# A change to a kernel

A Trainium2 kernel in raw Bass. Each change is traced through the code before it is run; then its result is given, and at the end why.

## The inputs

From the reference program:

~~~python
D_MODEL = 1024
BATCH = 1
SEQ = 512
DEPTH = 2
DEC_BATCH = 1
DEC_SEQ = 32
PAST_LEN = 256
CHUNK = 64
HEAD_DIM = 64
H_A = 8
H_B = 4
H_C = 16
D_A = H_A * HEAD_DIM
D_B = H_B * 2 * HEAD_DIM
D_C = H_C * HEAD_DIM
IN_AB = 3 * D_A + 3 * D_B
IN_C = 3 * D_C + H_C
A_LEFT_CHUNKS = 8
A_PAST = A_LEFT_CHUNKS * CHUNK
A_BAND = A_PAST + CHUNK
REL_CLIP = 128
D_FF = 2816
N_SUB = 3
MACARON_W = 0.5
Q_BLOCK = 128
EPS = 1e-6
NEG_INF = -1e30
FORGET_BIAS_INIT = 3.0
ATTN_SCALE = HEAD_DIM ** -0.5
kernel_name = 'hybrid_chunk_stream_encoder_step'
_drawn_inputs = setup_inputs
def setup_inputs(seed: int = 0) -> dict:
    key = jax.random.key(seed)
    ks = jax.random.split(key, 32)
    n_even = (DEPTH + 1) // 2
    n_odd = DEPTH // 2
    a_win = min(A_PAST, PAST_LEN)
    def nrm(k, shape, s):
        return jax.random.normal(k, shape, jnp.float32) * s
    return {
        'x_prompt': nrm(ks[0], (BATCH, SEQ, D_MODEL), 1.0),
        'x_sample': nrm(ks[1], (DEC_BATCH, DEC_SEQ, D_MODEL), 1.0),
        'c_prompt': nrm(ks[2], (BATCH, D_MODEL), 1.0),
        'c_sample': nrm(ks[3], (DEC_BATCH, D_MODEL), 1.0),
        'cache_a_k': nrm(ks[4], (n_even, DEC_BATCH, a_win, H_A, HEAD_DIM), 1.0),
        'cache_a_v': nrm(ks[5], (n_even, DEC_BATCH, a_win, H_A, HEAD_DIM), 1.0),
        'cache_b_k': nrm(ks[6], (n_even, DEC_BATCH, PAST_LEN, H_B, 2 * HEAD_DIM), 1.0),
        'cache_b_v': nrm(ks[7], (n_even, DEC_BATCH, PAST_LEN, H_B, 2 * HEAD_DIM), 1.0),
        'cache_c_k': nrm(ks[8], (n_odd, DEC_BATCH, PAST_LEN, H_C, HEAD_DIM), 1.0),
        'cache_c_v': nrm(ks[9], (n_odd, DEC_BATCH, PAST_LEN, H_C, HEAD_DIM), 1.0),
        'cache_c_logf': jax.nn.log_sigmoid(FORGET_BIAS_INIT + nrm(ks[10], (n_odd, DEC_BATCH, PAST_LEN, H_C), 1.0)),
        'w_ada': nrm(ks[11], (DEPTH, D_MODEL, 3 * N_SUB * D_MODEL), 0.1 * D_MODEL ** -0.5),
        'b_ada': nrm(ks[12], (DEPTH, 3 * N_SUB * D_MODEL), 0.02),
        'norm_pre': 1.0 + nrm(ks[13], (DEPTH, N_SUB, D_MODEL), 0.05),
        'norm_post': 1.0 + nrm(ks[14], (DEPTH, N_SUB, D_MODEL), 0.05),
        'ffn_w_gate': nrm(ks[15], (DEPTH, 2, D_MODEL, D_FF), D_MODEL ** -0.5),
        'ffn_w_up': nrm(ks[16], (DEPTH, 2, D_MODEL, D_FF), D_MODEL ** -0.5),
        'ffn_w_down': nrm(ks[17], (DEPTH, 2, D_FF, D_MODEL), D_FF ** -0.5),
        'w_in_ab': nrm(ks[18], (n_even, D_MODEL, IN_AB), D_MODEL ** -0.5),
        'w_out_ab': nrm(ks[19], (n_even, D_A + D_B, D_MODEL), (D_A + D_B) ** -0.5),
        'relpos_a': nrm(ks[20], (n_even, H_A, 2 * REL_CLIP + 1), 0.2),
        'lambda_b': nrm(ks[21], (n_even, 4, HEAD_DIM), 0.1),
        'subln_b': 1.0 + nrm(ks[22], (n_even, 2 * HEAD_DIM), 0.05),
        'w_in_c': nrm(ks[23], (n_odd, D_MODEL, IN_C), D_MODEL ** -0.5),
        'b_f': FORGET_BIAS_INIT + nrm(ks[24], (n_odd, H_C), 0.5),
        'w_out_c': nrm(ks[25], (n_odd, D_C, D_MODEL), D_C ** -0.5),
    }
def setup_inputs(seed=0):
    import zlib
    import numpy as np
    out = dict(_drawn_inputs(seed))
    spreads = {}
    factors = {'relpos_a': 2.927}
    for name, (base, spread) in spreads.items():
        noise = np.random.default_rng([zlib.crc32(name.encode()), seed]).standard_normal(out[name].shape)
        drawn = base * np.exp(spread * noise) if base else spread * noise
        out[name] = __import__('jax').numpy.asarray(drawn.astype(out[name].dtype))
    for name, factor in factors.items():
        out[name] = (out[name] * factor).astype(out[name].dtype)
    return out
~~~

## The kernel

This version passes the check below. Parts that the changes do not touch are left out, as marked.

~~~python
from contextlib import ExitStack
import numpy as np
import concourse.bass as bass
from concourse import mybir
F32 = mybir.dt.float32
F32R = mybir.dt.float32r
I32 = mybir.dt.int32
ALU = mybir.AluOpType
ACT = mybir.ActivationFunctionType
AX = mybir.AxisListType
P = 128
DM = 1024
KT = DM // P
SEQ, DEC, PAST = 512, 32, 256
TOK = SEQ + DEC
# ... lines 16 to 18 left out
QT = SEQ // P
# ... lines 20 to 23 left out
NSUB = 6
# ... lines 25 to 136 left out
    for j, kind in enumerate(KIND):
# ... lines 138 to 178 left out
def program(nc, ins, outs):
    (x_prompt, x_sample, c_prompt, c_sample, ca_k, ca_v, cb_k, cb_v, cc_k, cc_v, cc_logf,
     w_ada, b_ada, norm_pre, norm_post, ffn_wg, ffn_wu, ffn_wd, w_in_ab, w_out_ab, relpos,
     lambda_b, subln_b, w_in_c, b_f, w_out_c) = ins
    (y_p, y_s, pa_k, pa_v, pb_k, pb_v, pc_k, pc_v, pc_lf, sa_k, sa_v, sb_k, sb_v, sc_k, sc_v, sc_lf) = outs
    ws = plan()
    U = ws.units
    def colblocks(w):
        return w.rearrange("(k p) (f n) -> f p k n", p=P, n=P)
    ada_d = [w_ada[l].rearrange("(u k p) (c n) -> c u p k n", p=P, n=JOB, k=2) for l in range(2)]
    gate_d = {j: colblocks(ffn_wg[j // 3, (j % 3) // 2]) for j in (0, 2, 3, 5)}
    up_d = {j: colblocks(ffn_wu[j // 3, (j % 3) // 2]) for j in (0, 2, 3, 5)}
    down_d = {j: colblocks(ffn_wd[j // 3, (j % 3) // 2]) for j in (0, 2, 3, 5)}
    inab_d = colblocks(w_in_ab[0])
    outab_d = colblocks(w_out_ab[0])
    inc_d = colblocks(w_in_c[0][:, 0:3 * DM])
    wfl_d = w_in_c[0][:, 3 * DM:3 * DM + 16].rearrange("(k p) n -> p k n", p=P)
# ... lines 196 to 202 stand in the diff
    def tokcols(prompt, sample):
        p = prompt.rearrange("(t q) (f n) -> f q t n", q=P, n=P)
        s = sample.rearrange("q (f n) -> f q n", n=P)
        return p, s
    def flat(a):
        return a[0, 0].rearrange("t h d -> t (h d)")
    kv_out = {"a": (tokcols(flat(pa_k), flat(sa_k)), tokcols(flat(pa_v), flat(sa_v))),
              "b": (tokcols(flat(pb_k), flat(sb_k)), tokcols(flat(pb_v), flat(sb_v))),
              "c": (tokcols(flat(pc_k), flat(sc_k)), tokcols(flat(pc_v), flat(sc_v)))}
    cache_in = {n: [flat(a).rearrange("(t q) (f n) -> f q t n", q=P, n=P) for a in kv]
                for n, kv in (("a", (ca_k, ca_v)), ("b", (cb_k, cb_v)), ("c", (cc_k, cc_v)))}
    with ExitStack() as ctx:
        def sem(name):
            return ctx.enter_context(nc.semaphore(name))
# ... lines 217 to 221 left out
        def sb(name, shape, dt=F32):
            t = sb_at(name, shape, dt, cursor[0])
            cursor[0] += (size(shape) + 31) // 32 * 32
            return t
# ... lines 226 to 251 left out
        causal = sb("causal", [P, P])
        eps = sb("eps", [P, 1])
        zero = sb("zero", [P, 1])
        warm = sb("warm", [P, 2 * NSUB])
        silu_c = sb("silu_c", [P, KT, 2])
        norms = sb("norms", [P, 2, NSUB, KT])
        ada_b = sb("ada_b", [P, 2, 9 * KT])
        co_scale = sb("co_scale", [P, 2, KT, 2])
        co_shift = sb("co_shift", [P, 2, KT, 2])
        co_gate = sb("co_gate", [P, 2, KT, 2])
        co_tmp = sb("co_tmp", [P, JB, 2])
        neg_max = sb("neg_max", [P, 10])
        row_sum = sb("row_sum", [P, 10])
        row_inv = sb("row_inv", [P, 10])
        neg_slope = sb("neg_slope", [P, 4])
# ... lines 267 to 273 stand in the diff
        act_lo = sb("act_lo", [P, FT, TOK], F32R)
        end = cursor[0]
        assert end <= nc.sbuf_usable_end, (end, nc.sbuf_usable_end)
        slot_hi = {("r", i): w_hi[:, i] for i in range(NREG)}
        slot_lo = {("r", i): w_lo[:, i] for i in range(NREG)}
        def slots(kind, n, at, cols=P):
            for i in range(n):
                hl = sb_at(f"{kind}_slot{i}", [P, 2, KT, cols], F32R, at + i * size([1, 2, KT, cols]))
                slot_hi[kind, i], slot_lo[kind, i] = hl[:, 0], hl[:, 1]
            return at + n * size([1, 2, KT, cols])
        assert slots("l", 2, lo_at) <= lo_at + size([1, KT, TOK])
        assert slots("x", 3, union + size([1, FT + 10, TOK])) <= end
        slots("e", 3, union + 2 * size([1, KT, TOK]))
        slot_hi["f", 0], slot_lo["f", 0] = f_hl[:, 0], f_hl[:, 1]
        def first_half(a, f):
# ... lines 289 to 324 left out
        ck_nat = sb("ck_nat", [P, 2, 2, P])
        cv_nat = sb("cv_nat", [P, 2, 2, P])
        ckT = sb("ckT", [P, 2, PAST])
        probs = sb("probs", [P, PSLOTS, SEQ])
        probsT = sb("probsT", [P, 2, QT, P])
        o_nat = sb("o_nat", [P, 2, P])
        inv_t = sb("inv_t", [P, 2, P])
        mixer_top = cursor[0]
        rel_bias = sb("rel_bias", [P, 8, 2 * P])
        dist = sb("dist", [P, SEQ])
        b_nat = sb("b_nat", [P, 4, QT + 1, P])
        assert cursor[0] <= nc.sbuf_usable_end, (cursor[0], end)
        dist_i = sb_at("dist_i", [P, SEQ], I32, mixer_top + 8 * 1024 + 2048)
        cursor[0] = mixer_top
        dk_b = sb("dk_b", [P, 2, 2, SEQ + PAST + DEC])
# ... lines 340 to 346 stand in the diff
        z_t = sb_at("z_t", [16, TOK], F32, mixer_top)
        e_t = sb_at("e_t", [16, TOK], F32, mixer_top + 2176)
        u_t = sb_at("u_t", [16, TOK], F32, mixer_top + 2 * 2176)
        l_t = sb_at("l_t", [16, TOK], F32, mixer_top + 3 * 2176)
        ones16 = sb_at("ones16", [16, TOK], F32, mixer_top + 4 * 2176)
        lin = ctx.enter_context(nc.psum_tensor("lin", [P, 4, 512], F32))
        ps_s = ctx.enter_context(nc.psum_tensor("ps_s", [P, 2, 512], F32))
        ps_t = ctx.enter_context(nc.psum_tensor("ps_t", [P, 512], F32))
        ps_o = ctx.enter_context(nc.psum_tensor("ps_o", [P, 512], F32))
        def pair(a):
            return lin[:, 2 * a:2 * a + 2, 0:HALF]
        def bank(b):
            return lin[:, b, 0:HALF]
        def half(a):
            return slice(a * HALF, (a + 1) * HALF)
        def groups(a):
            return ((0, slice(0, HALF)),) if a == 0 else ((0, slice(HALF, SEQ)), (1, slice(SEQ, TOK)))
# ... lines 364 to 445 left out
        inv_out = sem("inv_out")
        inv_spread = sem("inv_spread")
        o_hi_done = sem("o_hi_done")
        o_lo_done = sem("o_lo_done")
        b_sq_done = sem("b_sq_done")
        b_std = sem("b_std")
        b_inv = sem("b_inv")
        b_scaled = sem("b_scaled")
        rel_done = sem("rel_done")
        rel_dram = sem("rel_dram")
        rel_spread = sem("rel_spread")
        rel_loaded = sem("rel_loaded")
        lam_landed = sem("lam_landed")
        lam_done = sem("lam_done")
# ... lines 460 to 467 stand in the diff
        nat_a = sem("nat_a")
        nat_ps = sem("nat_ps")
        nat_v = sem("nat_v")
        stored = sem("stored")
        block = ctx.enter_context(nc.Block())
        def mixer_counts(kind):
            c = [dict(s=0, tr=0, pv=0, ot=0, inv=0, comb=0) for _ in range(10)]
            for st in range(9):
                n = dict(c[st])
                k = who(kind, st - 1)
                if st >= 1:
                    n["s"] += 10
                    n["tr"] += 5 if k == "b" else 10
                    n["pv"] += 5
# ... lines 482 to 494 left out
        class Stage:
            def __init__(self, kind, st):
# ... lines 497 to 504 left out
                self.order = [(t, hh) for t in (3, 2, 1, 0, QT) for hh in (0, 1)]
# ... lines 506 to 509 left out
            def tile_of(self, p_off):
                p = self.st + p_off
                return p // 2 if self.kind == "ab" else p
            def unit(self, k):
                return U["q", self.j, self.st, k]
        def stages(emit, kind, after_first=None):
# ... lines 516 to 546 left out
        def keys(t):
            return (t + 1) * P if t < QT else PAST + DEC
# ... lines 549 to 593 left out
        def _(sp):
# ... lines 595 to 634 left out
            for j, kind in enumerate(KIND):
                if kind == "ffn":
                    for f in range(FT):
# ... lines 638 to 642 left out
                        if j == 0 and f == 3:
                            sp.wait_ge(rel_dram, 32)
                            sp.dma_start(rel_scratch[:, :, :], rel_rows.rearrange("h (o n) -> h o n", o=1)
                                         .broadcast_to([8, P, 384])).then_inc(rel_spread, 16)
# ... lines 647 to 650 left out
                else:
                    if kind == "c":
                        load(("f", j), wfl_d, 16)
                    for st in range(8):
# ... lines 655 to 659 left out
                        if kind == "ab" and st == 0:
                            sp.wait_ge(rel_spread, 16)
                            sp.wait_ge(unit_done, ws.after(("d", 0, 7, 2)))
                            for hd in range(8):
                                src = bass.AP(rel_scratch.tensor, 384 * P * hd + P - 1, [[384 - 1, P], [1, 2 * P]])
                                sp.dma_start(rel_bias[:, hd, :], src).then_inc(rel_loaded, 16)
# ... lines 666 to 668 left out
            for n, (a, t) in enumerate(nat_order):
                c = slice(a * SEQ, a * SEQ + DM // 2)
# ... lines 671 to 680 left out
        def _(pool):
# ... lines 682 to 685 left out
            nc.gpsimd.memset(eps[:], EPS).then_inc(pool_const, 1)
            nc.gpsimd.memset(zero[:], 0.0).then_inc(pool_const, 1)
            nc.gpsimd.memset(sel[:], 0.0).then_inc(pool_const, 1)
            for h in range(4):
                nc.gpsimd.memset(neg_slope[:, h:h + 1], -(2.0 ** (-8.0 * (h + 1) / 4))).then_inc(pool_const, 1)
            pool.wait_ge(pool_const, 10)
            nc.gpsimd.affine_select(out=ident[:], in_=ident[:], compare_op=ALU.not_equal, fill=1.0, base=0,
                                    pattern=[[-1, P]], channel_multiplier=1).then_inc(pool_const, 1)
            nc.gpsimd.affine_select(out=causal[:], in_=causal[:], compare_op=ALU.is_ge, fill=NEG, base=0,
                                    pattern=[[-1, P]], channel_multiplier=1).then_inc(pool_const, 1)
            for g in range(2):
                pool.wait_ge(pool_const, 12 + g)
                nc.gpsimd.memset(sel[HD * g:HD * g + HD, g:g + 1], 1.0).then_inc(pool_const, 1)
            pool.wait_ge(pool_const, 14)
            pool.dma_start(lam_in[:].rearrange("p a d -> p (a d)"),
# ... lines 701 to 706 stand in the diff
                pool.wait_ge(y_done, n + 1)
                if m == 0:
                    nc.gpsimd.tensor_tensor(total, xs, ys, ALU.mult).then_inc(xy_added, 1)
                    return
                pool.wait_ge(xy_added, n - 1)
                q, b = slot_before(j, a, m)
                if q in APART[KIND[j]]:
                    pool.wait_ge(mean_done, 2 + 2 * j + b + 1)
                product = nc.gpsimd.tensor_tensor(xy[:, half(n % 2)], xs, ys, ALU.mult)
                if m in APART[KIND[j]]:
                    product.then_inc(xy_added, 1)
                    return
                product.then_inc(xy_done, 1)
                xy_n[0] += 1
                pool.wait_ge(xy_done, xy_n[0])
                pool.wait_ge(xy_added, n)
                nc.gpsimd.tensor_tensor(total, total, xy[:, half(n % 2)], ALU.add).then_inc(xy_added, 1)
            xy_n = [0]
            def norm_y(j, a, tiles):
                pool.wait_ge(rstd_done, 2 * j + a + 1)
                for m in tiles:
                    pool.wait_ge(y_done, last_before(j, m, a) + 1)
                    nc.gpsimd.tensor_tensor(y[:, m, half(a)], y[:, m, half(a)], rstd[:, a, :], ALU.mult)\
                        .then_inc(y_norm_p, 1)
            def add_x(j, a, tiles):
                for m in tiles:
                    pool.wait_ge(y_norm_p, y_norms(j, a, m)[0])
                    nc.gpsimd.tensor_tensor(x[:, m, half(a)], x[:, m, half(a)], y[:, m, half(a)], ALU.add)\
# ... lines 735 to 764 left out
                norm_y(j, 0, range(6, KT))
                add_x(j, 0, (6,))
                cross(j, 5, 1)
                add_x(j, 0, (7,))
                cross(j, 6, 1)
                cross(j, 7, 1)
                norm_y(j, 1, range(2, KT))
                add_x(j, 1, (6, 7))
            def kv(st):
                if st.st < 8:
                    n = who(st.kind, st.st)
                    pool.wait_ge(pv_done, st.at("pv"))
                    settle(pool)
                    pool.dma_start(ck_nat[:, st.new], cache_in[n][0][st.tile_of(0)]).then_inc(cache_k[st.new], 16)
                    pool.dma_start(cv_nat[:, st.new], cache_in[n][1][st.tile_of(0)]).then_inc(cache_v[st.new], 16)
# ... lines 780 to 797 stand in the diff
                if kind == "ffn":
                    if j + 1 < NSUB:
                        ffn_end(j)
                    else:
                        last_end(j)
                    continue
                pool.wait_ge(unit_done, ws.after(("d", j - 1, 7, 2)))
                if kind == "ab":
                    nc.gpsimd.iota(dist_i[:], pattern=[[-1, SEQ]], base=SEQ - P, channel_multiplier=1)\
# ... lines 807 to 813 stand in the diff
                    pool.dma_start(pc_lf[0, 0].rearrange("(t q) h -> q t h", q=P), lf_nat[:, 0:QT, :]).then_inc(lf_stored, 16)
                    pool.dma_start(sc_lf[0, 0], lf_nat[0:DEC, QT, :]).then_inc(lf_stored, 16)
                mixer_end(j)
        @block.tensor
        def _(pe):
            steps = [0]
            def out_part(j, m, k):
                u = U["o", j, m]
                if k == 0:
                    pe.wait_ge(lo_done, u["idx"] + 1)
                w_h, w_l = slot_hi[u["hl"]], slot_lo[u["hl"]]
                for n, (w, mv) in enumerate(((w_h, o_hi), (w_h, o_lo), (w_l, o_hi))):
                    for a in (0, 1):
                        i = nc.tensor.matmul(bank(2 * m + a), w[:, k, :], mv[:, k, half(a)],
                                             start=k == 0 and n == 0, stop=k == KT - 1 and n == 2)
# ... lines 829 to 922 left out
            def spread(j, a, n):
# ... lines 924 to 929 left out
                for g in range(NG):
                    m = nc.tensor.matmul(root_bank(j, a, n)[:, g * GT:(g + 1) * GT],
                                         ident[:, 32 * g:32 * g + 1].broadcast_to([P, P]), root[:, a, n - 1, :],
# ... lines 933 to 938 left out
            def head_bank(j, kind, a, i, name):
# ... lines 940 to 955 left out
                elif k is None:
                    pe.wait_ge(fl_done, 1)
# ... lines 958 to 1053 left out
            def stage(st):
# ... lines 1055 to 1075 left out
                def turn(i):
# ... lines 1077 to 1092 left out
                    else:
                        pe.wait_ge(cache_k[new], 16 * (st.same_new + 1))
                        nc.tensor.transpose(ps_t[0:DEC, 0:P], kT[:, new, SEQ:TOK], ident[:])
                        nc.tensor.transpose(ps_t[0:DEC, P:2 * P], vT[:, SEQ:TOK], ident[:])
# ... lines 1097 to 1101 left out
                def scores(j):
                    t, hh = order[j]
                    par, r = st.par, rows(order[j][0])
                    hs = slice(HD * hh, HD * hh + HD)
                    q0 = t * P if t < QT else SEQ
# ... lines 1107 to 1119 left out
                    else:
                        out = score_bank(j, t)
                        nc.tensor.matmul(out[:, 0:PAST], lhs, ckT[hs, par, :], start=True, stop=True)
                        m = nc.tensor.matmul(out[:, PAST:PAST + DEC], lhs, kT[hs, par, SEQ:TOK],
                                             start=True, stop=True)
                    m.then_inc(s_ps, 1)
                def transpose_probs(j, q):
# ... lines 1127 to 1138 left out
                    else:
# ... lines 1140 to 1142 left out
                        m = nc.tensor.transpose(ps_t[0:DEC, 2 * P:2 * P + DEC], probs[0:DEC, slot, PAST:PAST + DEC],
                                                ident[0:DEC, 0:DEC])
                    m.then_inc(tr_ps, 1)
                def values(j, q):
                    t, hh = order[j]
# ... lines 1148 to 1171 left out
                def pair_values(n):
# ... lines 1173 to 1179 left out
                    for b in range(blocks):
                        for hh in (0, 1):
                            hs = slice(HD * hh, HD * hh + HD)
                            if t < QT:
                                lhs, rhs = v_nat[:, par, b, hs], probsT[:, hh, b, :]
                            elif b < 2:
                                lhs, rhs = cv_nat[:, par, b, hs], probsT[:, hh, b, 0:DEC]
                            else:
                                lhs, rhs = v_nat[0:DEC, par, QT, hs], probsT[0:DEC, hh, b, 0:DEC]
                            m = nc.tensor.matmul(ps_o[hs, c], lhs, rhs, start=b == 0, stop=b == blocks - 1)
                    m.then_inc(pv_done, 1)
                def turn_normed(hd, out, out_dec):
                    pe.wait_ge(b_scaled, hd + 1)
                    if hd == 0:
                        pe.wait_ge(kv_evac, evs)
                    else:
                        pe.wait_ge(o_lo_done, 20 + 2 * hd)
                    for t in range(QT):
                        m = nc.tensor.transpose(out[:, t * P:(t + 1) * P], b_nat[:, hd, t, :], ident[:])
                    m.then_inc(ot_ps, 1)
                    nc.tensor.transpose(out_dec, b_nat[0:DEC, hd, QT, :], ident[0:DEC, 0:DEC]).then_inc(ot_ps, 1)
                if st.st == 0:
# ... lines 1202 to 1208 stand in the diff
                    for i in range(3):
                        turn(i)
                    return
                for s in range(STEPS + 2):
                    if st.new is not None and s < LIN_STEPS:
                        lin_chunk(s, 0)
                        lin_chunk(s, 1)
                    if st.st == 8:
                        for m, k in OUT_PART[st.kind].get(s, ()):
                            if k == 0:
                                pe.wait_ge(kv_evac, evs)
                            if k == OUT_LAST[st.kind]:
                                pe.wait_ge(o_lo_done, st.at("ot"))
                            if k > OUT_LAST[st.kind]:
# ... lines 1223 to 1242 left out
            for j, kind in enumerate(KIND):
# ... lines 1244 to 1249 left out
                else:
                    def turn_forget():
                        pe.wait_ge(fl_done, FL_DECAY)
                        for t in range(QT + 1):
                            m = nc.tensor.transpose(ps_s[0:rows(t), 0, 16 * t:16 * t + 16],
                                                    logf[:, t * P:t * P + rows(t)], ident[0:16, 0:16])
                        m.then_inc(fl_ps, 1)
                        for t in range(QT + 1):
                            t0 = t * P if t < QT else SEQ + PAST
                            m = nc.tensor.transpose(ps_s[0:rows(t), 1, 16 * t:16 * t + 16],
                                                    decay[:, t0:t0 + rows(t)], ident[0:16, 0:16])
# ... lines 1261 to 1282 left out
        def _(act):
# ... lines 1284 to 1327 left out
            def std_out(j, a):
# ... lines 1329 to 1331 left out
                nc.scalar.activation(root[:, a, 0, :], stat(0), ACT.Sqrt, bias=eps[:, 0:1]).then_inc(std_done, 1)
# ... lines 1333 to 1335 left out
            def std_x(j, a):
                act.wait_ge(var_done, 2 + 2 * j + a + 1)
                nc.scalar.activation(root[:, a, 1, :], mean_c[:, a, :], ACT.Sqrt, bias=eps[:, 0:1]).then_inc(std_done, 1)
# ... lines 1339 to 1366 left out
            def load_table(n, func):
                nc.scalar.activation(warm[:, n:n + 1], eps[:, 0:1], func)
# ... lines 1369 to 1479 left out
            def project_mixer(j, kind):
# ... lines 1481 to 1484 left out
                load_table(2 * j + 1, ACT.Sqrt)
# ... lines 1486 to 1492 left out
            def project_ffn(j):
                names = [("d", j, m, c) for m, c in down_units()]
                load_table(2 * j + 1, ACT.Sqrt)
# ... lines 1496 to 1523 left out
            for a in (0, 1):
                act.wait_ge(var_done, a + 1)
                nc.scalar.activation(root[:, a, 1, :], mean_c[:, a, :], ACT.Sqrt, bias=eps[:, 0:1]).then_inc(std_done, 1)
            hidden(0, 0, range(0, 4))
            split(("g", 0, 0))
            rows_of(2)
            rows_of(3)
            def first_stage(st, evac, empty_turn):
                j = st.j
                for k in range(3):
                    evac(k, 0)
                hidden(j, 1, range(KT))
                if st.kind == "c":
                    forget_act()
                for k in range(3):
                    evac(k, 1)
                split(("q", j, 1, 0))
                for i in range(3):
                    empty_turn(i)
# ... lines 1543 to 1549 stand in the diff
                plan_t = tr_plan(st)
                def evac(k, a=None):
                    halves = (0, 1) if a is None else (a,)
                    act.wait_ge(unit_done, ws.count[("q", st.j, st.st, k), halves[-1]])
                    dst = (kT[:, st.new, :], vT[:], qT[:, st.new, :])[k]
                    src = pair((0, 1, 0)[k]) if a is None else bank((0, 2, 3)[k])
                    nc.scalar.activation(two(dst) if a is None else dst[:, half(a)], src, ACT.Copy,
                                         scale=HD ** -0.5 if k == 2 else 1.0).then_inc(kv_evac, 1)
                def empty_turn(i):
                    n = plan_t.index((i, "turn"))
                    act.wait_ge(tr_ps, st.at("tr") + n + 1)
                    if i < 2:
                        if i == 0:
                            act.wait_ge(kv_stored[st.new], 64 * st.same_new)
                        dst = (v_nat if i else k_nat)[:, st.new, 0:QT, :].rearrange("p t n -> p (t n)")
# ... lines 1565 to 1595 left out
                def out_hi(q):
# ... lines 1597 to 1599 left out
                    nc.scalar.activation(o_hi[:, st.tile_of(-1), t * P:t * P + r], o_nat[:, q % 2, 0:r], ACT.Copy)\
                        .then_inc(o_hi_done, 1)
                def b_square(q):
                    t = order[2 * q][0]
                    r = rows(t)
                    act.wait_ge(o_read, st.at("pv") + q + 1)
                    act.wait_ge(b_sq_done, 5 * st.tile_of(-1) + q)
                    nc.scalar.activation(o_nat[0:r, 0, :], b_nat[0:r, st.tile_of(-1), t, :], ACT.Square,
                                         accum_out=b_sq[0:r, st.tile_of(-1), t:t + 1]).then_inc(b_sq_done, 1)
                if st.st == 0:
                    first_stage(st, evac, empty_turn)
                    return
                lag = 3 if att == "b" else 2
                if st.kind == "ab" and st.st == 7:
                    b_root(0, 3)
                for s in range(STEPS + 2):
# ... lines 1616 to 1622 stand in the diff
                        if s in (4, 8, 12):
                            evac(s // 4 - 1)
                        if s == 12 and att != "b":
                            empty_turn(2)
                    if st.st == 8 and s in (3, 6):
                        split(("o", st.j, s // 3))
                    if st.st == 8 and s == 11:
                        act.wait_ge(s_ps, st.at("s") + 10)
                        split(("o", st.j, 3))
                    j = s - lag - 2
                    if att != "b" and 0 <= j < 10 and j % 2:
                        out_hi(j // 2)
                    j = s - lag - 1
                    if att != "b" and 0 <= j < 10 and j % 2:
                        inv_copy(j // 2)
# ... lines 1638 to 1648 left out
            def b_root(h0, h1):
# ... lines 1650 to 1652 left out
                nc.scalar.activation(heads, heads, ACT.Sqrt, scale=1.0 / P, bias=eps[:, 0:1]).then_inc(b_std, 1)
            def normed_hi(hd, src, src_dec):
                act.wait_ge(ot_ps, 2 * hd + 1)
                nc.scalar.activation(o_hi[:, 4 + hd, 0:SEQ], src, ACT.Copy).then_inc(o_hi_done, 1)
                act.wait_ge(ot_ps, 2 * hd + 2)
                nc.scalar.activation(o_hi[:, 4 + hd, SEQ:TOK], src_dec, ACT.Copy).then_inc(o_hi_done, 1)
# ... lines 1659 to 1680 left out
        def _(dve):
            def split(name):
# ... lines 1683 to 1685 left out
                nc.vector.tensor_tensor(w_all(w_l, u["tiles"]), raw_all(u, w_l),
                                        w_all(w_h, u["tiles"]).bitcast(F32), ALU.subtract).then_inc(lo_done, 1)
            halves_split = [0]
            def half_split(u, part):
# ... lines 1690 to 1695 left out
                i = nc.vector.tensor_tensor(slot_lo[u["hl"]][:, t, :], raw[:, u["slot"], t, :],
                                            slot_hi[u["hl"]][:, t, :].bitcast(F32), ALU.subtract)
# ... lines 1698 to 1704 left out
            def accumulate(n, k):
# ... lines 1706 to 1711 left out
                for r in range(4):
                    kt, g = 2 * k + r // 2, r % 2
                    if kt == 0:
                        i = nc.vector.tensor_scalar(acc[:, g, :], w[:, 0, :], silu_c[:, 0, g:g + 1], None, ALU.mult)
                    else:
                        dve.wait_ge(acc_step, 16 * nth + 4 * k + r - 1)
                        i = nc.vector.scalar_tensor_tensor(acc[:, g, :], w[:, r // 2, :], silu_c[:, kt, g:g + 1],
                                                           acc[:, g, :], ALU.mult, ALU.add)
# ... lines 1720 to 1722 left out
            def fold(nth):
                dve.wait_ge(acc_step, 16 * nth + 16)
                step(nc.vector.tensor_tensor(acc[0:HD, 0, :], acc[0:HD, 0, :], acc[HD:P, 0, :], ALU.add))
                nc.vector.tensor_tensor(acc[HD:P, 0, :], acc[0:HD, 1, :], acc[HD:P, 1, :], ALU.add).then_inc(acc_folded, 1)
            def coefs(n):
# ... lines 1728 to 1730 left out
                def spread(a):
                    return a.rearrange("p (k o) -> p k o", o=1).broadcast_to([P, JB, 2])
# ... lines 1733 to 1735 left out
                if kind == 0:
                    nc.vector.tensor_tensor(co_shift[:, par, tiles, :], src, bias, ALU.add).then_inc(job_coef, 1)
                    return
                step(nc.vector.tensor_tensor(co_tmp[:], src, bias, ALU.add))
                gain = spread(norms[:, kind - 1, j, tiles])
                if kind == 1:
                    nc.vector.scalar_tensor_tensor(co_scale[:, par, tiles, :], co_tmp[:], 1.0, gain, ALU.add, ALU.mult)\
# ... lines 1743 to 1745 left out
                step(nc.vector.scalar_tensor_tensor(g, co_tmp[:], 1.0, gain, ALU.add, ALU.mult))
                if KIND[j] == "ffn":
                    nc.vector.tensor_scalar(g, g, 0.5, None, ALU.mult).then_inc(job_coef, 1)
                else:
                    dve.sem_inc(job_coef, 1)
            def add_squares(j, m, a):
# ... lines 1752 to 1756 left out
                nc.vector.tensor_tensor(total, total, square_slot(n - 2 * KT * j)[:, kinds, :], ALU.add)\
                    .then_inc(sq_added, 1)
            def invert(count, a, n):
                dve.wait_ge(std_done, count)
                nc.vector.reciprocal(root[:, a, n, :], root[:, a, n, :]).then_inc(root_done, 1)
# ... lines 1762 to 1766 left out
            def new_mean(j, a):
                r, q, mx = root[:, a, 0, :], q_c[:, a, :], mean_c[:, a, :]
                dve.wait_ge(root_done, rstd_at(j, a, 1))
                var(nc.vector.tensor_tensor(q, stat(1), r, ALU.mult))
                var(nc.vector.scalar_tensor_tensor(q, stat(2), 2.0, q, ALU.mult, ALU.add))
                var(nc.vector.tensor_tensor(q, q, r, ALU.mult))
                var(nc.vector.tensor_tensor(q, q, mx, ALU.add))
                nc.vector.tensor_scalar(mx, q, 0.0, None, ALU.max).then_inc(var_done, 1)
            def renew(j, a, m):
# ... lines 1776 to 1778 left out
                if m in NORM_V[j - 1]:
                    if m == 0:
                        dve.wait_ge(rstd_done, 2 * (j - 1) + a + 1)
                    nc.vector.tensor_tensor(y[:, m, half(a)], y[:, m, half(a)], root_bank(j - 1, a, 1), ALU.mult)\
# ... lines 1783 to 1786 left out
                nc.vector.tensor_tensor(x[:, m, half(a)], x[:, m, half(a)], y[:, m, half(a)], ALU.add)\
                    .then_inc(x_done_v, 1)
            def scale(j, a, m):
# ... lines 1790 to 1801 left out
                for g, c in groups(a):
                    k = nc.vector.scalar_tensor_tensor(pre[:, m, c], x[:, m, c], co_scale[:, j % 2, m, g:g + 1],
                                                       root_bank(j - 1, a, 2)[:, c.start - a * HALF:c.stop - a * HALF],
                                                       ALU.mult, ALU.mult)
                k.then_inc(pre_done, 1)
            def low(j, a, m):
                dve.wait_ge(h_hi_done, 2 * KT * j + KT * a + m + 1)
                for g, c in groups(a):
                    k = nc.vector.scalar_tensor_tensor(h_lo[:, m, c], pre[:, m, c], co_shift[:, j % 2, m, g:g + 1],
                                                       h_hi[:, m, c].bitcast(F32), ALU.add, ALU.subtract)
# ... lines 1812 to 1828 left out
            def product(j, i):
# ... lines 1830 to 1833 left out
                nc.vector.tensor_tensor(hidden_work(i), hidden_work(i), gate_out(i, True), ALU.mult).then_inc(prod_done, 1)
            def act_low(j, i):
# ... lines 1836 to 1840 left out
                nc.vector.tensor_tensor(act_lo[:, f, c], work[:, f % 2, c], act_hi[:, f, c].bitcast(F32), ALU.subtract)\
# ... lines 1842 to 2006 left out
            nc.vector.tensor_reduce(sel4[:], ident[:].rearrange("p (g c) -> p c g", c=32)[:, 0:2, :], AX.X, ALU.add)\
                .then_inc(sel4_done, 1)
            dve.wait_ge(vec_const, 2)
            for m in range(KT + 1):
                if m < KT:
                    dve.wait_ge(xt_ps, m + 1)
                    nc.vector.tensor_copy(x[:, m, 0:SEQ], lin[:, 2 * (m % 2), :])
                    nc.vector.tensor_copy(x[:, m, SEQ:TOK], lin[:, 2 * (m % 2) + 1, 0:DEC]).then_inc(x_copied, 1)
                if m > 1:
# ... lines 2016 to 2018 left out
                    nc.vector.tensor_tensor(sums[:, :, 0, :], sums[:, :, 0, :], two(work[:, (m - 1) % 2, :]), ALU.add)\
# ... lines 2020 to 2022 left out
            nc.vector.tensor_tensor(lam_p, lam_in[:, 0:4:2, :], lam_in[:, 1:4:2, :], ALU.mult).then_inc(lam_done, 1)
            dve.wait_ge(lam_done, 1)
            nc.vector.tensor_reduce(lam[:, 0:2], lam_p, AX.X, ALU.add).then_inc(lam_done, 1)
# ... lines 2026 to 2029 left out
            step(nc.vector.tensor_tensor(lam[:, 4:5], lam[:, 3:4], lam[:, 2:3], ALU.subtract))
            step(nc.vector.tensor_scalar(lam[:, 7:8], lam[:, 4:5], -LAM_INIT, None, ALU.add))
            step(nc.vector.tensor_scalar(sub_g[:], sub_g[:], 1.0 - LAM_INIT, None, ALU.mult))
            dve.wait_ge(rel_dram, 16)
            nc.vector.tensor_copy(rel_rev[:, P - 1:3 * P], rel_in[:, ::-1]).then_inc(rel_done, 1)
            nc.vector.tensor_copy(rel_rev[:, 0:P - 1], rel_in[:, 2 * REL:2 * REL + 1].broadcast_to([8, P - 1]))\
# ... lines 2036 to 2054 left out
            def first_stage(st):
# ... lines 2056 to 2058 left out
                else:
# ... lines 2060 to 2065 left out
                    step(nc.vector.scalar_tensor_tensor(dist[:], dist[:], -1.0, dist[:], ALU.mult, ALU.max))
                    step(nc.vector.memset(dist[0:HD, SEQ - HD:SEQ], 1e35))
# ... lines 2068 to 2070 left out
            def stage(st):
                order, att = st.order, st.att
                lag = 3 if att == "b" else 2
                def add_bias(j):
                    t, hh = order[j]
# ... lines 2076 to 2082 left out
                    if att == "a":
                        hd = 2 * st.tile_of(-1) + hh
                        near = 2 * P if 0 < t < QT else P if t == 0 else P + DEC
                        if n > near:
                            nc.vector.tensor_scalar(dst[:, 0:n - near], src[:, 0:n - near], rel_bias[0:r, hd, 0:1],
                                                    None, ALU.add)
                        lo = 0 if t else P
                        i = nc.vector.tensor_tensor(dst[:, n - near:n], src[:, n - near:n],
                                                    rel_bias[0:r, hd, lo:lo + near], ALU.add)
                    elif att == "b":
                        d0 = SEQ - P - (t * P if t < QT else PAST)
                        i = nc.vector.scalar_tensor_tensor(dst[:, 0:n], dist[0:r, d0:d0 + n],
                                                           neg_slope[0:r, bass.ds(st.tile_of(-1), 1)],
                                                           src[:, 0:n], ALU.mult, ALU.add)
                    else:
                        hd = 2 * st.tile_of(-1) + hh
                        k0 = 0 if t < QT else SEQ
                        if j == 0:
                            dve.wait_ge(dk_in[st.par], 32 * (st.same_att - 3))
                        i = nc.vector.scalar_tensor_tensor(dst[:, 0:n], src[:, 0:n], dqT[0:r, t, bass.ds(hd, 1)],
                                                           dk_b[0:r, st.par, hh, k0:k0 + n], ALU.add, ALU.subtract)
                    i.then_inc(s_added, 1)
                    dve.wait_ge(s_added, st.at("s") + j + 1)
                    if att == "c":
                        nc.vector.tensor_tensor(dst[:, n - r:n], dst[:, n - r:n], causal[0:r, 0:r], ALU.add)\
# ... lines 2108 to 2111 left out
                def invert(j):
                    r = rows(order[j][0])
                    dve.wait_ge(exp_done, st.at("s") + j + 1)
                    nc.vector.reciprocal(row_inv[0:r, j:j + 1], row_sum[0:r, j:j + 1]).then_inc(inv_done, 1)
# ... lines 2116 to 2120 left out
                    nc.vector.tensor_copy(inv_wide[0:r, n % 2, :].rearrange("p (h d) -> p h d", h=2),
                                          pair.broadcast_to([r, 2, HD])).then_inc(inv_spread, 1)
                def combine(q):
# ... lines 2124 to 2127 left out
                    nc.vector.tensor_scalar(probs[0:r, b, 0:n], probs[0:r, b, 0:n], row_inv[0:r, 2 * q + 1:2 * q + 2],
                                            lam[0:r, 7:8], ALU.mult, ALU.mult).then_inc(comb_half, 1)
                    dve.wait_ge(comb_half, st.at("comb") + q + 1)
                    nc.vector.scalar_tensor_tensor(probs[0:r, a, 0:n], probs[0:r, a, 0:n], row_inv[0:r, 2 * q:2 * q + 1],
                                                   probs[0:r, b, 0:n], ALU.mult, ALU.add).then_inc(comb_done, 1)
                def take(q):
                    t = order[2 * q][0]
                    r = rows(t)
                    if att == "b":
                        dve.wait_ge(pv_done, st.at("pv") + q + 1)
                        nc.vector.tensor_copy(b_nat[0:r, st.tile_of(-1), t, :], ps_o[0:r, (q % 2) * P:(q % 2) * P + P])\
# ... lines 2139 to 2141 left out
                    nc.vector.tensor_tensor(o_nat[:, q % 2, 0:r], ps_o[:, (q % 2) * P:(q % 2) * P + r],
                                            inv_t[:, q % 2, 0:r], ALU.mult).then_inc(o_read, 1)
                def out_lo(q):
# ... lines 2145 to 2148 left out
                    nc.vector.tensor_tensor(o_lo[:, st.tile_of(-1), c], o_nat[:, q % 2, 0:r],
                                            o_hi[:, st.tile_of(-1), c].bitcast(F32), ALU.subtract).then_inc(o_lo_done, 1)
# ... lines 2151 to 2180 left out
            def b_inverse(h0, h1):
                heads = b_sq[:, h0:h1, :].rearrange("p h t -> p (h t)")
                dve.wait_ge(b_std, 1 + h0 // 3)
                nc.vector.reciprocal(heads, heads).then_inc(b_inv, 1)
                dve.wait_ge(b_inv, 2 + h0 // 3)
            def b_scale(hd, t):
                r = rows(t)
                i = nc.vector.scalar_tensor_tensor(b_nat[0:r, hd, t, :], b_nat[0:r, hd, t, :], b_sq[0:r, hd, t:t + 1],
                                                   sub_g[0:r, :], ALU.mult, ALU.mult)
                if t == QT:
                    i.then_inc(b_scaled, 1)
            def normed_lo(hd, src, src_dec):
                dve.wait_ge(o_hi_done, 20 + 2 * hd + 1)
                nc.vector.tensor_tensor(o_lo[:, 4 + hd, 0:SEQ], src, o_hi[:, 4 + hd, 0:SEQ].bitcast(F32),
                                        ALU.subtract).then_inc(o_lo_done, 1)
                dve.wait_ge(o_hi_done, 20 + 2 * hd + 2)
                nc.vector.tensor_tensor(o_lo[:, 4 + hd, SEQ:TOK], src_dec, o_hi[:, 4 + hd, SEQ:TOK].bitcast(F32),
                                        ALU.subtract).then_inc(o_lo_done, 1)
            def forget_gate():
                count = [0]
                def fl(ins, wait=True):
                    count[0] += 1
                    ins.then_inc(fl_done, 1)
# ... lines 2204 to 2210 stand in the diff
                logits(0)
# ... lines 2212 to 2226 stand in the diff
                                                ALU.mult, ALU.add), False)
                dve.wait_ge(fl_ps, 1)
                fl(nc.vector.tensor_tensor_scan(decay[:, SEQ:SEQ + PAST], ones16[:, 0:PAST], ps_s[0:16, 0, 0:PAST], 0.0,
                                                ALU.mult, ALU.add))
                fl(nc.vector.tensor_copy(l_t[:, 0:1], decay[:, SEQ + PAST - 1:SEQ + PAST]))
                fl(nc.vector.tensor_scalar(decay[:, SEQ:SEQ + PAST], decay[:, SEQ:SEQ + PAST], l_t[:, 0:1], None,
                                           ALU.subtract))
                assert count[0] == FL_DECAY
            for j, kind in enumerate(KIND):
                if kind == "ffn":
                    gate_up(j)
                    project_ffn(j)
                    continue
                stages(stage, kind)
# ... lines 2241 to 2251 left out
_INS = ["x_prompt", "x_sample", "c_prompt", "c_sample", "cache_a_k", "cache_a_v", "cache_b_k", "cache_b_v",
        "cache_c_k", "cache_c_v", "cache_c_logf", "w_ada", "b_ada", "norm_pre", "norm_post", "ffn_w_gate",
        "ffn_w_up", "ffn_w_down", "w_in_ab", "w_out_ab", "relpos_a", "lambda_b", "subln_b", "w_in_c", "b_f",
        "w_out_c"]
_OUTS = [(1, SEQ, DM), (1, DEC, DM),
         (1, 1, SEQ, 8, HD), (1, 1, SEQ, 8, HD), (1, 1, SEQ, 4, 2 * HD), (1, 1, SEQ, 4, 2 * HD),
         (1, 1, SEQ, 16, HD), (1, 1, SEQ, 16, HD), (1, 1, SEQ, 16),
         (1, 1, DEC, 8, HD), (1, 1, DEC, 8, HD), (1, 1, DEC, 4, 2 * HD), (1, 1, DEC, 4, 2 * HD),
         (1, 1, DEC, 16, HD), (1, 1, DEC, 16, HD), (1, 1, DEC, 16)]
def kernel(**inputs):
# ... lines 2262 to 2265 left out
    for name in _INS:
        a = np.ascontiguousarray(inputs[name])
        arrays[f"in_{name}"] = a
        ins.append(nc.dram_tensor(f"in_{name}", a.shape, mybir.dt.from_np(a.dtype), kind="ExternalInput").ap())
    outs = [nc.dram_tensor(f"out_{i}", shape, F32, kind="ExternalOutput").ap() for i, shape in enumerate(_OUTS)]
# ... lines 2271 to 2273 left out
~~~

## The check

Each version is built for the chip and then run in the instruction-level simulator with its race detector on. The run must end, and the outputs must be finite and agree with the reference within bounds. A version can fail by a data race, a semaphore race, a deadlock, NaN or inf, wrong values, a read of memory that it has not written, or a refusal by the build. The simulator fills memory that was never written with NaN and refuses most reads of bytes that still belong to an earlier tile. The race detector takes semaphore waits and drains, with what follows from them, as order. Queue order serves between TensorE's matmuls and transposes, except in the row-tile case below; on another engine it does not order a compute instruction's write after an earlier compute instruction's read, whatever the distance. It also counts as data races, when nothing orders them, two engines on one PSUM bank and 32-partition quadrant, reads included; two matmuls from different row tiles of one tiling mode into one bank and quadrant; and two Pool instructions in which different Q7 cores both read or both write the same 16 partitions, the cores being counted from each operand's start partition. A wait on an engine's compute instruction covers its earlier compute instructions. Most reads of SBUF or PSUM bytes last written under another tensor's name are refused, padding included.

## Change 1, to the kernel above

~~~diff
--- before.py
+++ after.py
@@ -196,7 +196,6 @@
     outc_d = colblocks(w_out_c[0])
     rel_rows = nc.dram_tensor("rel_rows", (8, 384), F32, kind="Internal").ap()
     rel_scratch = nc.dram_tensor("rel_scratch", (8, P, 384), F32, kind="Internal").ap()
-    dec_scratch = nc.dram_tensor("decay_scratch", (16, SEQ + PAST + DEC), F32, kind="Internal").ap()
     def job_d(n, u):
         layer, job = divmod(n, NJOB // 2)
         return ada_d[layer][job, u]
@@ -267,7 +266,7 @@
         lam = sb("lam", [P, 8])
         sub_g = sb("sub_g", [P, P])
         b_sq = sb("b_sq", [P, 4, QT + 1])
-        b_warm = sb("b_warm", [P, 1])
+        bf_col = sb("bf_col", [16, 1])
         f_hl = sb("f_hl", [P, 2, KT, 16], F32R)
         union = cursor[0]
         act_hi = sb("act_hi", [P, FT, TOK], F32R)
@@ -340,7 +339,6 @@
         dqT = sb("dqT", [P, QT + 1, 16])
         lf_nat = sb("lf_nat", [P, QT + 1, 16])
         clf_nat = sb("clf_nat", [P, 2, 16])
-        bf_col = sb("bf_col", [16, 1])
         logf = sb("logf", [16, TOK])
         decay = sb("decay", [16, SEQ + PAST + DEC])
         assert cursor[0] <= nc.sbuf_usable_end, (cursor[0], end)
@@ -460,8 +458,8 @@
         fl_done = sem("fl_done")
         fl_act = sem("fl_act")
         fl_in = sem("fl_in")
+        bf_in = sem("bf_in")
         fl_ps = sem("fl_ps")
-        fl_dram = sem("fl_dram")
         dk_in = [sem(f"dk_in{k}") for k in range(2)]
         masked = sem("masked")
         settled = sem("settled")
@@ -701,6 +699,7 @@
                            lambda_b[0].rearrange("(o a) d -> o (a d)", o=1).broadcast_to([P, 4 * HD])).then_inc(lam_landed, 16)
             pool.dma_start(sub_g[:], subln_b[0:1, :].broadcast_to([P, P])).then_inc(lam_landed, 16)
             pool.dma_start(rel_in[:], relpos[0]).then_inc(rel_dram, 16)
+            pool.dma_start(bf_col[:], b_f.rearrange("a h -> h a")).then_inc(bf_in, 16)
             def cross(j, m, a):
                 n = last_before(j, m, a)
                 xs, ys, total = x[:, m, half(a)], y[:, m, half(a)], sums[:, a, 2, :]
@@ -780,18 +779,16 @@
                     if n == "c":
                         if st.st == 0:
                             pool.wait_ge(fl_done, FL_DECAY)
-                            pool.dma_start(dec_scratch[:, :], decay[:]).then_inc(fl_dram, 16)
-                            pool.wait_ge(fl_dram, 16)
                         for hh in range(2):
+                            hd = 2 * st.tile_of(0) + hh
                             pool.dma_start(dk_b[:, st.new, hh, :],
-                                           dec_rows[2 * st.tile_of(0) + hh].broadcast_to([P, SEQ + PAST + DEC])
+                                           decay[hd:hd + 1, :].broadcast_to([P, SEQ + PAST + DEC])
                                            ).then_inc(dk_in[st.new], 16)
                     pool.wait_ge(tr_out, st.at("tr") + (counts[st.kind][st.st + 1]["tr"] - counts[st.kind][st.st]["tr"]))
                     settle(pool)
                     for src, (dp, ds) in zip((k_nat, v_nat), kv_out[n]):
                         pool.dma_start(dp[st.tile_of(0)], src[:, st.new, 0:QT, :]).then_inc(kv_stored[st.new], 16)
                         pool.dma_start(ds[st.tile_of(0)], src[0:DEC, st.new, QT, :]).then_inc(kv_stored[st.new], 16)
-            dec_rows = dec_scratch.rearrange("h (o n) -> h o n", o=1)
             pool.wait_ge(rel_done, 2)
             pool.dma_start(rel_rows[:, :], rel_rev[:]).then_inc(rel_dram, 16)
             for j, kind in enumerate(KIND):
@@ -807,7 +804,6 @@
                         .then_inc(pool_const, 1)
                 else:
                     pool.dma_start(clf_nat[:], cc_logf[0, 0].rearrange("(t q) h -> q t h", q=P)).then_inc(fl_in, 16)
-                    pool.dma_start(bf_col[:], b_f.rearrange("a h -> h a")).then_inc(fl_in, 16)
                 stages(kv, kind)
                 if kind == "c":
                     pool.wait_ge(fl_act, 4)
@@ -1202,7 +1198,7 @@
                     head(st.j, st.kind)
                     if st.kind == "c":
                         pe.wait_ge(var_done, 2 * st.j + 2)
-                        pe.wait_ge(fl_in, 32)
+                        pe.wait_ge(fl_in, 16)
                         for t in range(2):
                             m = nc.tensor.transpose(ps_s[0:16, 0, t * P:(t + 1) * P], clf_nat[:, t, :], ident[:])
                         m.then_inc(fl_ps, 1)
@@ -1543,7 +1539,7 @@
             def forget_act():
                 act.wait_ge(fl_done, 3)
                 nc.scalar.activation(e_t[:], e_t[:], ACT.Exp).then_inc(fl_act, 1)
-                act.wait_ge(fl_done, 4)
+                act.wait_ge(fl_done, 5)
                 nc.scalar.activation(l_t[:], u_t[:], ACT.Ln).then_inc(fl_act, 1)
             def stage(st):
                 order, att = st.order, st.att
@@ -1616,7 +1612,7 @@
                     if att == "b" and st.st == 8 and s in (0, 2, 4):
                         normed_hi(s // 2, lin[:, 2, :], lin[:, 3, 0:DEC])
                     if att == "b" and st.st == 8 and s == 13:
-                        nc.scalar.activation(b_warm[:, 0:1], eps[:, 0:1], ACT.Sqrt)
+                        nc.scalar.activation(warm[:, 2:3], eps[:, 0:1], ACT.Sqrt)
                     if st.new is not None:
                         if s == 12 and att == "b":
                             empty_turn(2)
@@ -2204,7 +2200,7 @@
                     if wait:
                         dve.wait_ge(fl_done, count[0])
                 def logits(a):
-                    dve.wait_ge(fl_in, 32)
+                    dve.wait_ge(bf_in, 16)
                     dve.wait_ge(unit_done, ws.count[("f", 4), a])
                     fl(nc.vector.tensor_scalar(z_t[:, half(a)], lin[0:16, 1, 0:HALF], bf_col[:, 0:1], None, ALU.add))
                 new_root(3, 1)
@@ -2212,15 +2208,15 @@
                 second_half(4)
                 logits(1)
                 fl(nc.vector.scalar_tensor_tensor(e_t[:], z_t[:], -1.0, z_t[:], ALU.mult, ALU.min))
+                fl(nc.vector.memset(ones16[:], 1.0), False)
                 dve.wait_ge(fl_act, 1)
                 fl(nc.vector.tensor_scalar(u_t[:], e_t[:], 1.0, None, ALU.add))
-                fl(nc.vector.scalar_tensor_tensor(logf[:], u_t[:], -1.0, e_t[:], ALU.add, ALU.subtract))
+                fl(nc.vector.scalar_tensor_tensor(logf[:], u_t[:], -1.0, e_t[:], ALU.add, ALU.subtract), False)
+                fl(nc.vector.reciprocal(e_t[:], u_t[:]))
+                fl(nc.vector.tensor_tensor(e_t[:], e_t[:], logf[:], ALU.mult))
+                fl(nc.vector.scalar_tensor_tensor(z_t[:], z_t[:], 0.0, e_t[:], ALU.min, ALU.add))
                 dve.wait_ge(fl_act, 2)
-                fl(nc.vector.reciprocal(u_t[:], u_t[:]))
-                fl(nc.vector.tensor_tensor(logf[:], logf[:], u_t[:], ALU.mult))
-                fl(nc.vector.tensor_tensor(l_t[:], l_t[:], logf[:], ALU.subtract))
-                fl(nc.vector.scalar_tensor_tensor(logf[:], z_t[:], 0.0, l_t[:], ALU.min, ALU.subtract))
-                fl(nc.vector.memset(ones16[:], 1.0))
+                fl(nc.vector.tensor_tensor(logf[:], z_t[:], l_t[:], ALU.subtract))
                 fl(nc.vector.tensor_tensor_scan(decay[:, 0:SEQ], ones16[:, 0:SEQ], logf[:, 0:SEQ], 0.0,
                                                 ALU.mult, ALU.add), False)
                 fl(nc.vector.tensor_tensor_scan(decay[:, SEQ + PAST:], ones16[:, 0:DEC], logf[:, SEQ:TOK], 0.0,
~~~

### Trace

1. The hunks, in order.
- `dec_scratch` in DRAM is dropped.
- `b_warm` is replaced in the permanent area by `bf_col` [16,1].
- The old `bf_col` in the mixer area is dropped, so `logf` and `decay` move down.
- Semaphore `bf_in` is added and `fl_dram` is dropped.
- The `bf_col` load moves into the Pool prologue and counts on `bf_in`.
- `dk_b` is now filled straight from `decay[hd:hd+1, :]` in SBUF, broadcast over 128 partitions. The `fl_dram` write and wait go, and `dec_rows` goes.
- The `bf_col` load on `fl_in` goes, and the PE wait on `fl_in` falls from 32 to 16.
- `forget_act` waits for `fl_done` 5 instead of 4 before Ln.
- The table warm-up writes `warm[:, 2:3]`.
- `logits` waits on `bf_in`.
- The forget-gate chain is reordered, with `e_t` and `z_t` as scratch and two instructions marked `False`.

2. `b_warm` [P,1] takes 4 bytes padded to 32, and so does `bf_col` [16,1]. `union` stays at the same byte, and the mixer area shrinks by 32 bytes. Space closes with no growth.

3. Who writes `bf_col` before it is read? The prologue has `pool.dma_start(bf_col[:], ...).then_inc(bf_in, 16)`. The only printed reader is `logits`, behind `dve.wait_ge(bf_in, 16)`. One DMA gives exactly 16, so the full count means that the data has landed. The bytes lie before `union`, outside the aliased regions. The PE's `fl_in` now gets one DMA, `clf_nat`, and `pe.wait_ge(fl_in, 16)` asks for its full count.

4. Does `fl_done` still reach its constant? New counts:
- logits(0) 1, logits(1) 2, the `e_t` minimum 3, `memset(ones16)` 4, `u_t` 5, `logf` 6
- reciprocal 7, product 8, `z_t` 9, `logf` subtraction 10
- scan 11, scan 12, scan over the cache 13, copy 14, subtract 15

The old chain:
- logits 1 and 2, `e_t` 3, `u_t` 4, `logf` 5, reciprocal 6, product 7, `l_t` 8, `logf` 9
- memset 10, scans 11 to 13, copy 14, subtract 15

Both end at 15, so `assert count[0] == FL_DECAY` holds if it held before.

5. The Activation side: `act.wait_ge(fl_done, 3)` guards Exp on `e_t`, and increment 3 is the instruction that writes it. The memset at 4 touches `ones16` only. `act.wait_ge(fl_done, 5)` guards Ln on `u_t`, and increment 5 is that writer. DVE waits for `fl_act` 1 before reading `e_t`. No circular wait appears: Exp needs 3, DVE's 5 needs Exp, and Ln needs 5.

6. The DVE instructions after count 5, one by one. `fl(... u_t ...)` has `wait=True`, so DVE waits for 5, which covers the memset at 4.
Next comes `scalar_tensor_tensor(logf[:], u_t[:], -1.0, e_t[:], ALU.add, ALU.subtract)` with `False`. It reads `u_t` and `e_t`, 16 partitions by 544 columns, writes `logf`, increments to 6 and no wait follows.
The next DVE instruction is `fl(nc.vector.reciprocal(e_t[:], u_t[:]))`, which writes all of `e_t`.
Is that write ordered after the preceding read of `e_t`? `fl` calls `ins.then_inc`, then `dve.wait_ge(fl_done, count[0])` only for the current instruction, after it has been issued. The wait for 7 therefore stands behind the reciprocal, not in front of it. Nothing lies between the two. The check's rule says that on an engine other than TensorE the queue does not order a write after an earlier read. Nor does the Trainium skill's Vector page make the pipeline DRAIN a substitute for a semaphore: it calls it a start-to-start gap and not a data-visibility fence. This is an unordered write after read on `e_t`, on every schedule.

7. Could another engine's wait supply the edge? Ln on Activation waits for 5 only and reads `u_t`; its `fl_act` 2 is waited for later, at the `logf` subtraction. Before the reciprocal DVE waits for nothing that follows increment 6. The edge is missing.

8. The rest of the chain. The product reads `logf`, whose increment 6 is covered by the wait for 7. The `z_t` update follows the wait for 8. `logf[:] = z_t - l_t` overwrites `logf` after its read by the product, waited for at 8, and reads `l_t` after `fl_act` 2. `u_t` is only read by Ln, the `logf` step and the reciprocal, so sharing it is harmless. The first two scans write different parts of `decay` and read finished data.

9. The `dk_b` load: `pool.wait_ge(fl_done, FL_DECAY)` covers every write of `decay`, and also the last reads of `z_t` to `ones16`, whose bytes `dk_b` overlays at `mixer_top`. A DMA source may repeat, as the DMA page says; here the step 0 is in the leading dimension. `hd` runs over 0,1 at the first stage, 8,9 midway and 14,15 at the last, inside 16 rows. Whether the builder objects to a partition step of 0 on an SBUF source is not stated by the Trainium skill; no printed line refuses it.

10. `warm[:, 2:3]` lies inside [P,12]. No printed call of `load_table` writes that column. The `warm` writes come from Activation and no printed line reads them. The new one comes at stage 8, step 13, after many cross-engine waits, so no fault can be shown.

11. Weighing: the counts, space and deadlock questions close. The `e_t` overwrite right behind its un-awaited reader is certain and comes before the first `dk_b` load. The values might come out right in the simulator, but the race detector should object. The forecast is a data race on `e_t` between the `logf` step and the reciprocal, with a small residual risk of a build refusal over the SBUF broadcast.

Verdict before the run: it fails with a data race (chance of passing: 6 in 100).

### Result

The version was refused by the build.

~~~text
ValueError: Cannot broadcast partition dimension for SBTensorHandle or PSumTensorHandle
  line 678, in program: @block.gpsimd
  line 807, in _: stages(kv, kind)
  line 514, in stages: emit(Stage(kind, 0))
  line 785, in kv: decay[hd:hd + 1, :].broadcast_to([P, SEQ + PAST + DEC])
~~~

## Trying a fix

The build refuses `decay[hd:hd + 1, :].broadcast_to([P, SEQ + PAST + DEC])` at line 785 of `kv`, reached from `stages(kv, kind)`. `decay` comes from `sb(...)`, so its leading dimension is the SBUF partition; the slice has one partition and the call asks for 128. The change set this off by replacing the broadcast of `dec_rows`, a view of DRAM. A repair must put the repeated row in DRAM again, as `rel_scratch` and the `subln_b` load do. That needs `dec_scratch`, its write after `FL_DECAY`, and a wait on `fl_dram` before the readers. No other printed line broadcasts an SBUF partition for a DMA. The race of step 6 was hidden by this refusal. Its cure is a wait for count 6 before `reciprocal` overwrites `e_t`, so the `False` on the `logf` step goes.

~~~diff
--- before.py
+++ after.py
@@ -197,4 +197,5 @@
     rel_rows = nc.dram_tensor("rel_rows", (8, 384), F32, kind="Internal").ap()
     rel_scratch = nc.dram_tensor("rel_scratch", (8, P, 384), F32, kind="Internal").ap()
+    dec_scratch = nc.dram_tensor("decay_scratch", (16, SEQ + PAST + DEC), F32, kind="Internal").ap()
     def job_d(n, u):
         layer, job = divmod(n, NJOB // 2)
@@ -460,4 +461,5 @@
         fl_in = sem("fl_in")
         bf_in = sem("bf_in")
+        fl_dram = sem("fl_dram")
         fl_ps = sem("fl_ps")
         dk_in = [sem(f"dk_in{k}") for k in range(2)]
@@ -780,8 +782,9 @@
                         if st.st == 0:
                             pool.wait_ge(fl_done, FL_DECAY)
+                            pool.dma_start(dec_scratch[:, :], decay[:]).then_inc(fl_dram, 16)
+                            pool.wait_ge(fl_dram, 16)
                         for hh in range(2):
-                            hd = 2 * st.tile_of(0) + hh
                             pool.dma_start(dk_b[:, st.new, hh, :],
-                                           decay[hd:hd + 1, :].broadcast_to([P, SEQ + PAST + DEC])
+                                           dec_rows[2 * st.tile_of(0) + hh].broadcast_to([P, SEQ + PAST + DEC])
                                            ).then_inc(dk_in[st.new], 16)
                     pool.wait_ge(tr_out, st.at("tr") + (counts[st.kind][st.st + 1]["tr"] - counts[st.kind][st.st]["tr"]))
@@ -790,4 +793,5 @@
                         pool.dma_start(dp[st.tile_of(0)], src[:, st.new, 0:QT, :]).then_inc(kv_stored[st.new], 16)
                         pool.dma_start(ds[st.tile_of(0)], src[0:DEC, st.new, QT, :]).then_inc(kv_stored[st.new], 16)
+            dec_rows = dec_scratch.rearrange("h (o n) -> h o n", o=1)
             pool.wait_ge(rel_done, 2)
             pool.dma_start(rel_rows[:, :], rel_rev[:]).then_inc(rel_dram, 16)
@@ -2212,5 +2216,5 @@
                 dve.wait_ge(fl_act, 1)
                 fl(nc.vector.tensor_scalar(u_t[:], e_t[:], 1.0, None, ALU.add))
-                fl(nc.vector.scalar_tensor_tensor(logf[:], u_t[:], -1.0, e_t[:], ALU.add, ALU.subtract), False)
+                fl(nc.vector.scalar_tensor_tensor(logf[:], u_t[:], -1.0, e_t[:], ALU.add, ALU.subtract))
                 fl(nc.vector.reciprocal(e_t[:], u_t[:]))
                 fl(nc.vector.tensor_tensor(e_t[:], e_t[:], logf[:], ALU.mult))
~~~

The source of `dk_b` is again the DRAM view that the passing kernel built, and its write is awaited before any read. The added wait for `fl_done` 6 separates the read of `e_t` from the `reciprocal`; the count still ends at 15, and SBUF totals do not move. The remaining risk lies in the early `bf_col` load, the `memset` of `ones16` over reused bytes, the shifted `logf` and `decay`, and the write to column 2 of `warm`. None shows a fault in printed lines. Chance of passing: 87 in 100.

The patched version passed the check.

The run confirms that the patched version builds and passes, though it was not run on a chip. The patch cures the refusal but gives up the direct fill from `decay`, bringing back `dec_scratch` and `fl_dram`. "A repair must put the repeated row in DRAM again" is too strong: the message refuses only a widened partition dimension. No run tested the `logf` wait alone, so the race of step 6 is not proven.

## Why change 1 failed

The rule comes from the builder: a handle in SBUF or PSUM cannot have its partition dimension, dimension 0, broadcast. The removed source was safe because `dec_rows` was a view of a `nc.dram_tensor`, where dimension 0 is no partition. Repeating a later dimension leaves the partitions alone, as `ident[:, 32 * g:32 * g + 1].broadcast_to([P, P])` does.

On a chip. The build refuses this version, so no program exists and nothing reaches a chip.

The trace in hindsight. Step 9 went wrong. It said "no printed line refuses it" and treated a partition step of 0 on an SBUF source as merely unstated. It did not set this source apart from the DRAM one it replaced. The printed code showed the difference: the removed source came from `nc.dram_tensor`, while `decay` comes from `sb(...)`. An SBUF broadcast that is printed in full, `ident[:, 32 * g:32 * g + 1].broadcast_to([P, P])`, leaves dimension 0 as it is, and the SBUF page makes dimension 0 special for engine operands. Step 11 then ranked the refusal as a small residual risk, although a build refusal comes before any race. Its forecast of a data race report was therefore wrong.

Steps 6 and 7 found a second fault, the reciprocal overwriting `e_t` right behind its un-awaited reader. By the check's stated rule it is likely a race, but no version that builds was run with it. The patched version does not have it: the `logf` step is again followed by a wait, now for count 6.

Step 9's "0,1 at the first stage, 8,9 midway and 14,15 at the last" agrees with `2 * st.tile_of(0) + hh`.

To carry over. When a DMA source moves from DRAM to an SBUF tensor, check each `broadcast_to` on it: a row broadcast that was legal on the DRAM view is refused if it widens dimension 0 of the SBUF handle. The message names SBUF and PSUM handles as such, so the same check is due wherever one is broadcast, not only as a DMA source.
